# A change to a kernel

A Trainium2 kernel in raw Bass. Each change is traced through the code before it is run; then its result is given, and at the end why.

## The inputs

From the reference program:

~~~python
D_MODEL = 1024
BATCH = 1
SEQ = 256
DEPTH = 1
MEM_LEN = 256
EPS = 1e-6
LRU_WIDTH = 512
LRU_BLOCKS = 8
LRU_BLOCK = LRU_WIDTH // LRU_BLOCKS
CONV_WIDTH = 4
LRU_C = 8.0
MLA_HEADS = 8
QK_NOPE = 64
QK_ROPE = 32
QK_HEAD = QK_NOPE + QK_ROPE
V_DIM = 64
Q_LORA = 256
KV_LORA = 128
MLA_WIDTH = MLA_HEADS * V_DIM
ROPE_THETA = 10000.0
Q_BLOCK = 128
MIX_WIDTH = LRU_WIDTH + MLA_WIDTH
OFF_Y = LRU_WIDTH
OFF_CQ = 2 * LRU_WIDTH
OFF_CKV = OFF_CQ + Q_LORA
OFF_KR = OFF_CKV + KV_LORA
IN_COLS = OFF_KR + QK_ROPE
MEM_HEADS = 4
MEM_HEAD_DIM = 128
MEM_WIDTH = MEM_HEADS * MEM_HEAD_DIM
D_FF = 2816
FFN_CONV = 3
DEPTH_2 = 2
HEAD_DIM = 64
N_ATTN_HEADS = D_MODEL // HEAD_DIM
N_DIFF_HEADS = N_ATTN_HEADS // 4
DIL_GROUPS = ((128, 1), (512, 4), (2048, 16))
HEADS_PER_DIL = (N_ATTN_HEADS - N_DIFF_HEADS) // len(DIL_GROUPS)
N_DIL_HEADS = HEADS_PER_DIL * len(DIL_GROUPS)
DIL_WIDTH = N_DIL_HEADS * HEAD_DIM
DIFF_QK_DIM = HEAD_DIM // 2
DIFF_V_WIDTH = N_DIFF_HEADS * HEAD_DIM
def setup_inputs(seed=0):
    out = dict(first_inputs(seed))
    for name, value in second_inputs(seed + 1).items():
        if name != "x":
            out[name + "_2"] = value
    return out
def setup_inputs(seed=0):
    import zlib
    import numpy as np
    out = dict(_drawn_inputs(seed))
    spreads = {}
    factors = {'lru_b_a': 8.0,
     'lru_b_i': 8.0,
     'mem_attn_norm': 6.776,
     'mem_norm': 3.802,
     'mem_q_norm': 3.429,
     'mem_k_norm': 3.421,
     'ffn_conv_b': 3.707,
     'attn_norm_2': 2.848,
     'dil_q_gain_2': 8.0,
     'dil_k_gain_2': 8.0,
     'diff_q_gain_2': 8.0,
     'diff_k_gain_2': 5.434,
     'diff_lambda_q2_2': 6.539,
     'diff_lambda_k2_2': 2.824,
     'diff_out_gain_2': 24.886,
     'hgrn_norm_2': 33.785,
     'hgrn_out_gain_2': 109.476,
     'ffn_norm_2': 8.0,
     'moe_norm_2': 7.232}
    for name, (base, spread) in spreads.items():
        noise = np.random.default_rng([zlib.crc32(name.encode()), seed]).standard_normal(out[name].shape)
        drawn = base * np.exp(spread * noise) if base else spread * noise
        out[name] = __import__('jax').numpy.asarray(drawn.astype(out[name].dtype))
    for name, factor in factors.items():
        out[name] = (out[name] * factor).astype(out[name].dtype)
    return out
~~~

## The kernel

This version passes the check below. Parts that the changes do not touch are left out, as marked.

~~~python
import math
import numpy as np
import concourse.bass as bass
from concourse import mybir
F32 = mybir.dt.float32
I32 = mybir.dt.int32
U32 = mybir.dt.uint32
ALU = mybir.AluOpType
ACT = mybir.ActivationFunctionType
AX = mybir.AxisListType.X
P = 128
S = 256
WORK = 13312
TT = S // P
D = 1024
KD = D // P
EPS = 1e-6
HALF = 512
# ... lines 19 to 22 left out
LC = LRU_W // P
Q_LORA, KV_LORA, ROPE = 256, 128, 32
HEADS, NOPE, QK, VD = 8, 64, 96, 64
# ... lines 26 to 29 left out
DIL_HEADS = 12
DIFF_HEADS = 4
HG_HEADS, CHUNK = 8, 64
NE, FE = 8, 3584
ECH = FE // HALF
E_UNITS = 6 * ECH
LAM_INIT = 0.8 - 0.6 * math.exp(-0.3 * 0)
FAR = 1.0e32
def offsets(sizes):
    at, out = 0, {}
# ... lines 40 to 58 left out
UNITS_AT, N_FIXED = offsets([("w_in", 4), ("w_in_tail", 2), ("w_mem_kv", 4), ("w_uq", 1), ("w_ukv", 1), ("w_out", 4),
                             ("w_mem_q", 2), ("w_mem_o", 2), ("w_up", FT), ("w_down", FT // 2), ("attn_w_in", 12),
                             ("attn_w_out", 4), ("ffn_gate_up", FT), ("ffn_w_down", FT // 2), ("hgrn_w_in", 16),
                             ("hgrn_w_out", 4)])
# ... lines 63 to 66 left out
for _c in range(ECH + 1):
    if _c < ECH:
        EXPERT_ORDER += [("gate", _c, 0), ("gate", _c, 1), ("up", _c, 0), ("up", _c, 1)]
# ... lines 70 to 78 stand in the diff
    def sb(name, shape, dt=F32):
# ... lines 80 to 85 left out
    hTh = sb("hTh", [KD, S], F32R)
    hTl = sb("hTl", [KD, S], F32R)
    hP = nc.alloc_sbuf_tensor_at("hP", [P, KD, S], F32, offset=hT_at)
    xn = sb("xn", [TT, D])
# ... lines 90 to 97 left out
    work_r = nc.alloc_sbuf_tensor_at("work_r", [P, WORK], F32R, offset=work_at)
    work_b = nc.alloc_sbuf_tensor_at("work_b", [P, 2 * WORK], mybir.dt.bfloat16, offset=work_at)
    ps = nc.alloc_psum_tensor("ps", [P, 8, HALF], F32)
# ... lines 101 to 105 left out
    def area(at, *shape, of=None):
        n = int(np.prod(shape))
        assert at + n <= WORK
        v = (work if of is None else of)[:, at:at + n]
        if len(shape) == 2:
            v = v.rearrange("p (a b) -> p a b", a=shape[0])
        if len(shape) == 3:
            v = v.rearrange("p (a b c) -> p a b c", a=shape[0], b=shape[1])
        return v
    def const(name, n, at=0):
        return consts[:, CONST[name] + at:CONST[name] + at + n]
    def col(name, c, n=1):
        return cols[:, COLS[name] + c:COLS[name] + c + n]
    def row(name, n):
        return rows[:, ROWS[name]:ROWS[name] + n]
# ... lines 121 to 123 left out
    SHARED = {
        "oT_hi": dict(mla=4, mem=2, attn=4, hgrn=4), "hid_hi": dict(ffn=FT, ffn2=FT), "hid": dict(ffn=FT, ffn2=FT),
        "att_scores": (16, 8, 20), "att_max": (16, 8, 20), "att_probs": (16, 8, 20),
        "att_transposed": (16, 8, 16), "att_probsT": (16, 8, 16), "att_weighted": (16, 8, 16), "att_out": (16, 8, 16),
# ... lines 128 to 135 stand in the diff
    for shared, parts in SHARED.items():
        start = 0
        for stage, n in (parts.items() if isinstance(parts, dict) else zip(("mla", "mem", "dil"), parts)):
            place[stage + "_" + shared] = (shared, start)
            start += n
    def sem(name):
        shared = place.get(name, (name, 0))[0]
        if shared not in sems:
            sems[shared] = nc.alloc_semaphore(shared)
        return sems[shared]
    def reached(name, value):
        return sem(name), value + place.get(name, (name, 0))[1]
# ... lines 148 to 181 left out
    aqk = [area(1024 * j, TT, HALF) for j in range(4)]
    av = [area(4096 + 512 * j, TT, 256) for j in range(4)]
# ... lines 184 to 195 stand in the diff
    kstT = hP[:, 0:4, :]
# ... lines 197 to 213 left out
    ssq, msum, std, rstd = tiny(16), tiny(16), tiny(16), tiny(16)
# ... lines 215 to 239 left out
    SCORE_BANK = (0, 1, 6)
    att = {}
    for s, at in ATT_AT.items():
        n = len(UNITS[s])
        att[s] = dict(s=[area(at + 256 * b, S) for b in range(3)], p=[area(at + 768 + 256 * b, S) for b in range(3)],
                      pT=[area(at + 1536 + 256 * b, S) for b in range(2)],
# ... lines 246 to 260 stand in the diff
    sp = {k: tiny(8) for k in ("a", "b", "c", "s", "s2", "p", "out")}
    lat = {k: tiny(4) for k in ("ssq", "ms", "std", "r")}
    osq = {k: tiny(2) for k in ("ssq", "ms", "std", "r")}
    heads_st = [sb(f"heads_st{i}", [64]) for i in range(3)]
# ... lines 265 to 269 left out
    attn_ms, attn_std = junk[:, 128:208], junk[:, 208:288]
# ... lines 271 to 282 left out
    def counted(ins, name, by=1):
# ... lines 284 to 286 left out
    def _(pe):
# ... lines 288 to 292 left out
        def split_product(out, terms, first=True, last=True, ready=None):
            for j, (sh, sl, mh, ml) in enumerate(terms):
                if ready is not None:
                    ready(j)
                nc.tensor.matmul(out, sh, mh, start=(first and j == 0), stop=False)
                nc.tensor.matmul(out, sh, ml, start=False, stop=False)
                ins = nc.tensor.matmul(out, sl, mh, start=False, stop=(last and j == len(terms) - 1))
            return ins
        def by_k(w, k, n):
            return [p[:, 0:k * n].rearrange("p (k n) -> p k n", k=k) for p in w]
        def accumulate(out, pairs, first=True, last=True):
# ... lines 304 to 372 left out
        def token_major(name, n0, srch, srcl, banks, width=HALF):
# ... lines 374 to 428 left out
        for t in range(TT):
            for h in range(2):
                ts, hs = slice(t * P, (t + 1) * P), slice(h * 384, (h + 1) * 384)
# ... lines 432 to 437 left out
        for t in range(TT):
            for h in range(2):
                ts, hs = slice(t * P, (t + 1) * P), slice(h * HALF, (h + 1) * HALF)
# ... lines 441 to 478 left out
        at_in, at_out = UNITS_AT["attn_w_in"], UNITS_AT["attn_w_out"]
# ... lines 480 to 501 stand in the diff
        def attn_turned(j):
            pe.wait_ge(*reached("attn_heads_normed", j + 1))
# ... lines 504 to 509 stand in the diff
                                                  aqk[j][:, t, 256 * i + c * P:256 * i + (c + 1) * P], ident)
                counted(ins, "attn_qkT_ps")
        def score(i):
            g, rs, c, _, _, _ = score_of(i)
            pe.wait_ge(*reached("attn_qkT", 2 * g + 2))
            if i > 0:
                pe.wait_ge(*reached("dil_att_read", i))
            nc.tensor.matmul(ps[:, S_BANK, 0:P], aqT[g][rs, c, 0:P], akT[g][rs, c, 0:P], start=True, stop=True)
# ... lines 518 to 529 stand in the diff
                ins = nc.tensor.transpose(ps[:, PT_BANK, b * P:(b + 1) * P], p[:, b * P:(b + 1) * P], ident)
            counted(ins, "dil_att_transposed")
        def weigh(j):
# ... lines 533 to 564 stand in the diff
            counted(ins, "attn_oT_ps")
        def attn_out(n, q):
# ... lines 567 to 575 stand in the diff
            if q == 3:
                release(at_out + n, "attn_x_change")
# ... lines 578 to 621 stand in the diff
                    lambda k: pe.wait_ge(*reached("ffn2_hid", k + 1)))
# ... lines 623 to 634 left out
        for half in range(2):
# ... lines 636 to 639 left out
            for h in range(4):
                for c in range(4):
                    q0 = 64 * (c % 2)
# ... lines 643 to 657 left out
            for c in range(4):
                q0, t = 64 * (c % 2), c // 2
# ... lines 660 to 693 left out
        before = const("before", P)
# ... lines 695 to 832 left out
    def _(act):
        A = nc.scalar.activation
        made = [0]
        def hi_to(m):
            for n in range(made[0], m):
                act.wait_ge(raw_loaded[n % RAW], 16 * (n // RAW + 1))
                if n >= SPLIT:
                    act.wait_ge(*released[n - SPLIT])
                A(wh[:, n % SPLIT, :], raw[:, n % RAW, :], ACT.Copy).then_inc(sem("hi_made"), 1)
            made[0] = max(made[0], m)
# ... lines 843 to 890 left out
        def oT_high(stage, groups, gain=1.0):
# ... lines 892 to 919 left out
        A(z, z, ACT.Sigmoid, scale=2.0 * math.sqrt(2.0 / math.pi)).then_inc(sem("gelu_sig"), 1)
# ... lines 921 to 988 left out
        for i in range(2):
            act.wait_ge(*reached("mla_head_ms", i + 1))
            A(heads_st[1][:, 16 * i:16 * i + 16], heads_st[0][:, 16 * i:16 * i + 16], ACT.Sqrt).then_inc(sem("mla_head_std"), 1)
        hi_to(UNITS_AT["w_ukv"] + 4)
        for g in range(8):
            act.wait_ge(*reached("mla_qkT_ps", g + 1))
            dst = (mqT if g < 4 else mkT)[0:QK, 2 * (g % 4):2 * (g % 4) + 2, :]
# ... lines 996 to 998 left out
        for t in range(TT):
# ... lines 1000 to 1004 left out
            A(junk[:, 0:HALF], mo[:, t, :], ACT.Square, accum_out=osq["ssq"][:, t:t + 1]).then_inc(sem("mla_ssq"), 1)
# ... lines 1006 to 1025 left out
        for f in range(FT + 2):
# ... lines 1027 to 1040 left out
            if f >= 2:
                j = f - 2
                act.wait_ge(*reached("ffn_product", j + 1))
                A(hidh[:, j, :], sg[j % 4], ACT.Copy).then_inc(sem("ffn_hid_hi"), 1)
        hi_to(UNITS_AT["attn_w_in"] + 2)
# ... lines 1046 to 1076 stand in the diff
              accum_out=dsum[:, n + 1:n + 2]).then_inc(sem("dil_att_probs"), 1)
        def turned(j):
            act.wait_ge(*reached("dil_att_transposed", j + 1))
# ... lines 1080 to 1140 stand in the diff
        for f in range(FT + 1):
# ... lines 1142 to 1145 left out
            if f >= 1:
                j = f - 1
                act.wait_ge(*reached("ffn2_gated_read", j + 1))
                A(hidh[:, j, :], sg[j % 4], ACT.Copy).then_inc(sem("ffn2_hid_hi"), 1)
        hi_to(UNITS_AT["hgrn_w_in"] + 2)
        A(rh[:], col("moe_w_router_2", 0, KD * NE), ACT.Copy).then_inc(sem("router_hi"), 1)
# ... lines 1152 to 1170 left out
        for g in range(24):
# ... lines 1172 to 1187 left out
            else:
                A(gv[:, g % 2, ((g - 20) // 2) * HALF:((g - 20) // 2 + 1) * HALF], ps[:, g % 8, :],
                  ACT.Copy).then_inc(sem("hgrn_in_read"), 1)
            if g % 2 == 1:
                hi_to(UNITS_AT["hgrn_w_in"] + (g // 2 if g < 16 else g - 8) + 4)
        for half in range(2):
# ... lines 1194 to 1205 left out
            for b in range(2):
                act.wait_ge(*reached("hgrn_o", 16 * (half + 1)))
                for t in range(TT):
                    dst = xn[:, t, (4 * half + 2 * b) * P:(4 * half + 2 * b + 2) * P].rearrange("p (a v) -> p a v", a=2)
# ... lines 1210 to 1273 left out
    def _(dve):
        V = nc.vector
        steps = [0]
        def step(ins):
            ins.then_inc(sem("vector_step"), 1)
            steps[0] += 1
            dve.wait_ge(*reached("vector_step", steps[0]))
# ... lines 1281 to 1283 left out
        def lo_to(m):
            for n in range(made[0], m):
                dve.wait_ge(sem("hi_made"), n + 1)
                V.tensor_tensor(wl[:, n % SPLIT, :], raw[:, n % RAW, :], wh[:, n % SPLIT, :].bitcast(F32),
                                ALU.subtract).then_inc(sem("lo_made"), 1)
            made[0] = max(made[0], m)
        def oT_low(stage, groups, gain=1.0):
# ... lines 1291 to 1348 left out
                        step(V.scalar_tensor_tensor(out=s, in0=u["dist"], scalar=-u["slope"], in1=src, op0=ALU.mult,
                                                    op1=ALU.add))
# ... lines 1351 to 1399 left out
        step(V.scalar_tensor_tensor(out=sp["p"], in0=sp["p"], scalar=1.0, in1=sp["s"], op0=ALU.add, op1=ALU.mult))
        step(V.tensor_scalar(sp["c"], sp["c"], 0.0, -8.0, ALU.max, ALU.mult))
        V.scalar_tensor_tensor(out=sp["out"], in0=sp["p"], scalar=-16.0, in1=sp["c"], op0=ALU.mult,
                               op1=ALU.add).then_inc(sem("softplus"), 1)
# ... lines 1404 to 1451 left out
        ins = V.reciprocal(ri[1][:, 2, :], ri[1][:, 0, :])
# ... lines 1453 to 1459 left out
        V.tensor_scalar(lat["ms"][:, 0:2], lat["ssq"][:, 0:2], 1.0 / Q_LORA, EPS, ALU.mult, ALU.add)
        step(V.tensor_scalar(lat["ms"][:, 2:4], lat["ssq"][:, 2:4], 1.0 / KV_LORA, EPS, ALU.mult, ALU.add))
# ... lines 1462 to 1486 left out
        turn = 2.0 * math.pi
# ... lines 1488 to 1546 left out
        V.tensor_scalar(osq["ms"], osq["ssq"], 1.0 / HALF, EPS, ALU.mult, ALU.add).then_inc(sem("mla_ms"), 1)
# ... lines 1548 to 1551 left out
        for c in range(LC):
            dve.wait_ge(*reached("mla_oT_hi", 2 * (c // 2) + 2))
            V.scalar_tensor_tensor(out=hTl[:, LC + c, :], in0=ps[:, c // 2, (c % 2) * S:(c % 2) * S + S],
                                   scalar=col("mla_out_norm", c), in1=hTh[:, LC + c, :].bitcast(F32), op0=ALU.mult,
                                   op1=ALU.subtract).then_inc(sem("mla_oT"), 1)
# ... lines 1557 to 1566 left out
        def low_hidden(stage, j):
            dve.wait_ge(*reached(stage + "_hid_hi", j + 1))
            V.tensor_tensor(hidl[:, j, :], sg[j % 4], hidh[:, j, :].bitcast(F32), ALU.subtract).then_inc(sem(stage + "_hid"), 1)
        norm("ffn_norm", UNITS_AT["w_up"] + 3)
        for f in range(FT + 2):
            if f < FT:
                dve.wait_ge(*reached("ffn_centre", f + 1))
                lo_to(UNITS_AT["w_up"] + f + 4)
                for tap in range(2):
                    for i in range(2):
                        w = col("ffn_conv_w", tap * 2 * 2 * FT + f + i * FT)
                        y, src = cv[f % 4][i], ps[:, f % 4, i * S:(i + 1) * S]
# ... lines 1579 to 1592 left out
        residual("ffn_x_change", 14, UNITS_AT["attn_w_in"])
# ... lines 1594 to 1607 stand in the diff
            V.tensor_scalar(m3[:, :, 0:n // 2], m3[:, :, 0:n // 2], 1.0, EPS * w, ALU.mult, ALU.add)
            V.tensor_scalar(m3[:, :, n // 2:n], m3[:, :, n // 2:n], 1.0 / w, EPS, ALU.mult,
                            ALU.add).then_inc(sem("attn_head_ms"), 1)
        def head_scale(j):
            w, n, ms, sd = head_parts(j)
            dve.wait_ge(*reached("attn_head_std", j + 1))
            step(V.reciprocal(ms, sd))
            heads = aqk[j].rearrange("p t (a b) -> p (t a) b", b=w)
            V.tensor_tensor(heads, heads, ms.unsqueeze(2).to_broadcast([P, TT * n, w]),
                            ALU.mult).then_inc(sem("attn_heads_normed"), 1)
        def biased(i):
            _, _, _, dist, slope, n = score_of(i)
            s = asc[i % 2]
            dve.wait_ge(*reached("dil_att_scores", i + 1))
            if i >= 2:
                dve.wait_ge(*reached("dil_att_probs", i - 1))
            V.scalar_tensor_tensor(out=s, in0=dist, scalar=-slope, in1=ps[:, S_BANK, 0:DIST_W], op0=ALU.mult,
                                   op1=ALU.add).then_inc(sem("dil_att_read"), 1)
# ... lines 1626 to 1646 stand in the diff
                p0, p1 = apr[2 * (h % 2)], apr[2 * (h % 2) + 1]
                V.scalar_tensor_tensor(out=p0[:, 0:P], in0=p1[:, 0:P], scalar=i4[:, 2:3], in1=p0[:, 0:P], op0=ALU.mult,
                                       op1=ALU.add)
                V.scalar_tensor_tensor(out=p0[:, P:], in0=p1[:, P:], scalar=i4[:, 3:4], in1=p0[:, P:], op0=ALU.mult,
# ... lines 1651 to 1666 stand in the diff
            al = alpha[:, 0].rearrange("p (g x) -> p g x", g=3)
# ... lines 1668 to 1670 left out
            V.tensor_tensor(al, a2[:, 0:1].to_broadcast([P, 3, 8]), nm, ALU.subtract).then_inc(sem("alpha_diff"), 1)
        def dilated_mixed():
            sm = dsum[:, 0:24].rearrange("p (g x) -> p g x", g=3)
# ... lines 1674 to 1748 stand in the diff
        for f in range(FT + 1):
# ... lines 1750 to 1759 left out
        V.tensor_tensor(rl[:], col("moe_w_router_2", 0, KD * NE), rh[:].bitcast(F32), ALU.subtract).then_inc(sem("router_lo"), 1)
        V.tensor_tensor(lbs["d"], col("hgrn_lb_logits_2", 8, 8), col("hgrn_lb_logits_2", 0, 8),
                        ALU.subtract).then_inc(sem("lb_diff"), 1)
# ... lines 1763 to 1778 left out
        at = UNITS_AT["hgrn_w_in"]
# ... lines 1780 to 1787 left out
        def factors(half, step_):
            hs = slice(4 * half, 4 * half + 4)
            b16 = chunks(gB[:, hs, :])
            if step_ == 0:
                if half == 1:
                    dve.wait_ge(*reached("hgrn_factors", 4))
                V.tensor_tensor(chunks(gD[:]), b16, b16[:, :, CHUNK // 2:CHUNK // 2 + 1].to_broadcast([P, 16, CHUNK]),
                                ALU.subtract).then_inc(sem("hgrn_d1"), 1)
            if step_ == 1:
                dve.wait_ge(*reached("hgrn_eq", 4 * half + 1))
                V.tensor_tensor(gQ[:], gQ[:], gq[:, hs, :], ALU.mult).then_inc(sem("hgrn_factors"), 1)
                dve.wait_ge(*reached("hgrn_eq", 4 * half + 2))
                V.tensor_tensor(gK[:], gK[:], gk[:, hs, :], ALU.mult).then_inc(sem("hgrn_factors"), 1)
                dve.wait_ge(*reached("hgrn_factors", 4 * half + 2))
                dve.wait_ge(*reached("hgrn_eq", 4 * half + 3))
                V.tensor_tensor(gq[:, hs, :], gq[:, hs, :], gD[:], ALU.mult).then_inc(sem("hgrn_factors"), 1)
# ... lines 1804 to 1810 left out
        def out_norm(half, step_):
            o = xn[:, :, half * HALF:(half + 1) * HALF]
            heads = o.rearrange("p t (h v) -> p t h v", v=P)
            st = [h[:, 8 * half:8 * half + 8] for h in heads_st]
# ... lines 1815 to 1891 left out
        step(V.scalar_tensor_tensor(out=tmp, in0=tmp, scalar=1.0, in1=sel, op0=ALU.add, op1=ALU.mult))
# ... lines 1893 to 1980 left out
def constants():
    c = np.zeros((P, N_CONST), np.float32)
    def put(name, v):
        v = np.asarray(v, np.float32).reshape(P, -1)
        c[:, CONST[name]:CONST[name] + v.shape[1]] = v
# ... lines 1986 to 1994 left out
    dist = []
# ... lines 1996 to 2006 left out
def lay_out(a):
# ... lines 2008 to 2014 left out
        elif name in ("mla_q_norm", "mla_k_norm"):
# ... lines 2016 to 2025 left out
    def put(n, m):
        units[n, :, 0:m.shape[1]] = m
# ... lines 2028 to 2030 left out
    def by_halves(at, w, width=HALF):
# ... lines 2032 to 2034 left out
    def by_rows(at, w):
        for j in range(w.shape[0] // S):
            put(at + j, k_tiles(w[j * S:(j + 1) * S]))
    U = UNITS_AT
# ... lines 2039 to 2048 left out
    for name, gate, up in (("w_up", w_up[:, :D_FF], w_up[:, D_FF:]),
                           ("ffn_gate_up", f["ffn_w_gate_2"][0], f["ffn_w_up_2"][0])):
        for j in range(FT):
            cut = slice(P * j, P * (j + 1))
            put(U[name] + j, k_tiles(np.concatenate([gate[:, cut], up[:, cut]], axis=1)))
# ... lines 2054 to 2064 stand in the diff
    by_halves(U["hgrn_w_in"] + 12, f["hgrn_w_in_2"][0][:, 2 * D:3 * D])
    by_rows(U["hgrn_w_out"], f["hgrn_w_out_2"][0])
# ... lines 2067 to 2099 left out
~~~

## The check

Each version is built for the chip and then run in the instruction-level simulator with its race detector on. The run must end, and the outputs must be finite and agree with the reference within bounds. A version can fail by a data race, a semaphore race, a deadlock, NaN or inf, wrong values, a read of memory that it has not written, or a refusal by the build. The simulator fills memory that was never written with NaN and refuses most reads of bytes that still belong to an earlier tile.

## Change 1, to the kernel above

~~~diff
--- before.py
+++ after.py
@@ -70,9 +70,6 @@
     if _c > 0:
         EXPERT_ORDER += [("down", _c - 1, 0), ("down", _c - 1, 1)]
 UNIT_OF = {u: j for j, u in enumerate(EXPERT_ORDER)}
-ATTN_PIECES = (((0, 0), (0, 1), (1, 0), (1, 1), (2, 0)),
-               ((2, 1), (3, 0), (3, 1), (4, 0), (4, 1), (5, 1)),
-               ((5, 0), (6, 0), (6, 1), (7, 0), (7, 1)))
 DIL_SLOPES = [2.0 ** (-8.0 * (h + 1) / 16) for h in range(16)]
 NORMS = ["attn_norm", "mem_norm", "mem_attn_norm", "ffn_norm", "attn_norm_2", "ffn_norm_2", "hgrn_norm_2", "moe_norm_2"]
 def build(nc, units_d, consts_d, cols_d, rows_d, moe_gain_d, lru_w_d, x_d, mem_d, pos_d, out_d):
@@ -128,8 +125,8 @@
         "qkT_ps": dict(mla=8, mem=4, attn=8), "qkT": dict(mla=8, mem=8, attn=8),
         "oT_ps": dict(mla=2, mem=2, attn=4, hgrn=4), "oT": dict(mla=4, mem=2, attn=4, hgrn=4),
         "x_change": dict(mixer=7, memory=5, ffn=14, attn=7, ffn2=14, hgrn=7),
-        "ms": dict(lru=1, latent=1, mem_k=1, mla_head=2, mla=1, mem_q=1, attn_head=4, diff=1, hgrn=2),
-        "std": dict(lru=1, latent=1, mem_k=1, mla_head=2, mla=1, mem_q=1, attn_head=4, diff=1, hgrn=2),
+        "ms": dict(lru=1, latent=1, mem_k=1, mla_head=2, mla=1, mem_q=1, attn_head=4, hgrn=2),
+        "std": dict(lru=1, latent=1, mem_k=1, mla_head=2, mla=1, mem_q=1, attn_head=4, hgrn=2),
         "gu": dict(ffn=FT, ffn2=FT), "gated_sigmoid": dict(ffn=FT, ffn2=FT), "gated_read": dict(ffn=FT, ffn2=FT),
     }
     place = {}
@@ -184,12 +181,15 @@
     aqT = [area(6144 + 1024 * j, 2, S) for j in range(4)]
     akT = [area(6656 + 1024 * j, 2, S) for j in range(4)]
     DIST_W = P + S
+    ATTN_STATS = ((48, 32), (0, 16), (16, 16), (32, 16))
     asc = [area(10240 + DIST_W * b, DIST_W) for b in range(2)]
     apr = [area(11008 + DIST_W * b, DIST_W) for b in range(4)]
     apT = [area(12544 + DIST_W * b, DIST_W) for b in range(2)]
-    asq = [area(9216, 1024), area(9216, 1024), area(9216, 1024), area(0, 1024)]
-    dsq = area(1024, 512)
+    asq = [area(9216, 1024), area(9216, 1024), area(9216, 1024), area(1024, 1024)]
+    dsq = area(9216, 512)
     S_BANK, PT_BANK, O_BANK, QT_BANKS = 4, 5, 6, (7, 3)
+    oTh = [area(0, 2, S, of=work_r)] + [hTh[:, 2 * g:2 * g + 2, :] for g in range(3)]
+    oTl = [area(512, 2, S, of=work_r)] + [hTl[:, 2 * g:2 * g + 2, :] for g in range(3)]
     gq, gk, gB = area(0, HG_HEADS, S), area(2048, HG_HEADS, S), area(4096, HG_HEADS, S)
     gv, gg = area(6144, TT, D), area(8192, TT, D)
     gD, gQ, gK = area(10240, 4, S), area(11264, 4, S), area(12288, 4, S)
@@ -246,15 +246,16 @@
                       nmax=tiny(n), sum=tiny(n), inv=tiny(n))
     dnmax, dsum, dinv = tiny(40), tiny(40), tiny(16)
     def score_of(i):
-        if i < DIL_HEADS:
-            g, hh = i // 4, i % 4
-            b = 64 * (hh % 2)
-            return g, slice(b, b + 64), hh // 2, const("dist", DIST_W, g * DIST_W), DIL_SLOPES[i], 2 * i
-        c = i - DIL_HEADS
-        b = 32 * (c % 4)
-        return 3, slice(b, b + 32), c // 4, const("dist", DIST_W, 3 * DIST_W), DIL_SLOPES[DIL_HEADS + c // 2], 24 + 2 * c
+        if i < 8:
+            b = 32 * (i % 4)
+            return 0, slice(b, b + 32), i // 4, const("dist", DIST_W, 3 * DIST_W), DIL_SLOPES[DIL_HEADS + i // 2], 24 + 2 * i
+        h = i - 8
+        g, hh = h // 4, h % 4
+        b = 64 * (hh % 2)
+        return g + 1, slice(b, b + 64), hh // 2, const("dist", DIST_W, g * DIST_W), DIL_SLOPES[h], 2 * h
     def value_of(j):
-        return (j // 4, j % 4, slice(64 * j, 64 * j + 64))
+        c = 64 * (j + DIL_HEADS if j < DIFF_HEADS else j - DIFF_HEADS)
+        return j // 4, j % 4, slice(c, c + 64)
     lam4 = tiny(8)
     warm = tiny(1)
     mla_gain = tiny(2)
@@ -480,22 +481,21 @@
         def attn_in(j, u, t):
             n = at_in + 3 * j + u
             hi, lo = unit(n)
-            o = 0
-            for k, part in ATTN_PIECES[u]:
-                width = (HALF, 256)[part]
-                out = (ps[:, t, :], ps[:, 2, 256 * t:256 * t + 256])[part]
+            width, ks = (256, range(KD)) if u == 2 else (HALF, range(4 * u, 4 * u + 4))
+            out = ps[:, 2, 256 * t:256 * t + 256] if u == 2 else ps[:, t, :]
+            if j > 0 and u == 0:
+                pe.wait_ge(*reached("attn_in_read", 3 * (j - 1) + 1 + t))
+            if j > 0 and u == 2 and t == 0:
+                pe.wait_ge(*reached("attn_in_read", 3 * j))
+            ts = slice(t * P, (t + 1) * P)
+            for i, k in enumerate(ks):
                 tile_ready(k)
-                if k == 0 and j > 0 and not (part == 1 and t == 1):
-                    pe.wait_ge(*reached("attn_in_read", 3 * (j - 1) + (3 if t == 1 else 1 + part)))
-                ts = slice(t * P, (t + 1) * P)
-                first, last = k == 0 and (part == 0 or t == 0), k == KD - 1
-                shared = part == 1
-                nc.tensor.matmul(out, hTh[:, k, ts], hi[:, o:o + width], start=first, stop=False, skip_group_check=shared)
-                nc.tensor.matmul(out, hTh[:, k, ts], lo[:, o:o + width], start=False, stop=False, skip_group_check=shared)
-                ins = nc.tensor.matmul(out, hTl[:, k, ts], hi[:, o:o + width], start=False, stop=last,
-                                       skip_group_check=shared)
-                o += width
-            if t == 1 or u == 2:
+                o = slice(width * i, width * (i + 1))
+                first, last = k == 0 and not (u == 2 and t == 1), k == KD - 1
+                nc.tensor.matmul(out, hTh[:, k, ts], hi[:, o], start=first, stop=False, skip_group_check=u == 2)
+                nc.tensor.matmul(out, hTh[:, k, ts], lo[:, o], start=False, stop=False, skip_group_check=u == 2)
+                ins = nc.tensor.matmul(out, hTl[:, k, ts], hi[:, o], start=False, stop=last, skip_group_check=u == 2)
+            if t == 1 or u == 1:
                 counted(ins, "attn_in")
             if t == 1:
                 release(n, "attn_in")
@@ -504,6 +504,8 @@
             for i in range(2):
                 if j > 0:
                     pe.wait_ge(*reached("attn_qkT", 2 * j - 1 + i))
+                if i == 0 and j == 2:
+                    pe.wait_ge(*reached("attn_oT", 1))
                 for c in range(2):
                     for t in range(TT):
                         ins = nc.tensor.transpose(ps[:, QT_BANKS[i], (2 * c + t) * P:(2 * c + t + 1) * P],
@@ -518,12 +520,12 @@
             counted(nc.tensor.matmul(ps[:, S_BANK, P:P + S], aqT[g][rs, c, P:S], akT[g][rs, c, :], start=True, stop=True),
                     "dil_att_scores")
         def turn(j):
-            if j < DIL_HEADS:
-                pe.wait_ge(*reached("dil_att_probs", j + 1))
+            if j < DIFF_HEADS:
+                pe.wait_ge(*reached("diff_combined", j + 1))
+                p = apr[2 * (j % 2)]
+            else:
+                pe.wait_ge(*reached("dil_att_probs", j + 5))
                 p = apr[j % 4]
-            else:
-                pe.wait_ge(*reached("diff_combined", j - DIL_HEADS + 1))
-                p = apr[2 * (j % 2)]
             if j > 0:
                 pe.wait_ge(*reached("dil_att_probsT", j))
             for b in range(3):
@@ -533,32 +535,34 @@
             g, h, _ = value_of(j)
             vs = slice(64 * h, 64 * h + 64)
             pT = apT[j % 2]
+            pe.wait_ge(*reached("attn_in_read", 3 * g + 3))
             pe.wait_ge(*reached("dil_att_probsT", j + 1))
             if j > 0:
                 pe.wait_ge(*reached("dil_att_out", j))
             accumulate(ps[:, O_BANK, 0:64], [(pT[:, 0:P], av[g][:, 0, vs])])
             counted(accumulate(ps[:, O_BANK, 64:P], [(pT[:, P:2 * P], av[g][:, 0, vs]), (pT[:, 2 * P:], av[g][:, 1, vs])]),
                     "dil_att_weighted")
+        def diff_tick(k):
+            if k < 8:
+                score(k)
+            if k >= 3 and k % 2 == 1:
+                turn((k - 3) // 2)
+            if k >= 4 and k % 2 == 0:
+                weigh((k - 4) // 2)
         def dil_tick(i):
             if i < DIL_HEADS:
-                score(i)
+                score(8 + i)
             if 0 <= i - 1 < DIL_HEADS:
-                turn(i - 1)
+                turn(DIFF_HEADS + i - 1)
             if 0 <= i - 2 < DIL_HEADS:
-                weigh(i - 2)
-        def diff_tick(k):
-            if k < 8:
-                score(DIL_HEADS + k)
-            if k >= 3 and k % 2 == 1:
-                turn(DIL_HEADS + (k - 3) // 2)
-            if k >= 4 and k % 2 == 0:
-                weigh(DIL_HEADS + (k - 4) // 2)
-        def attn_oT(g):
-            pe.wait_ge(*reached("attn_mixed", 1 if g < 3 else 2))
-            pe.wait_ge(*reached("attn_qkT", 8))
-            if g > 0:
-                pe.wait_ge(*reached("attn_oT", g))
-            for c in (2 * g, 2 * g + 1):
+                weigh(DIFF_HEADS + i - 2)
+        def attn_oT(n):
+            pe.wait_ge(*reached("attn_mixed", n + 1))
+            pe.wait_ge(*reached("attn_qkT", 4 if n == 0 else 8))
+            if n > 0:
+                pe.wait_ge(*reached("attn_oT", n))
+            c0 = (6, 0, 2, 4)[n]
+            for c in (c0, c0 + 1):
                 for t in range(TT):
                     ins = nc.tensor.transpose(ps[:, QT_BANKS[0], (c % 2) * S + t * P:(c % 2) * S + (t + 1) * P],
                                               xn[:, t, c * P:(c + 1) * P], ident)
@@ -567,9 +571,13 @@
             w = by_k(unit(at_out + n), 2, D)
             t, h = q // 2, q % 2
             ts, hs = slice(t * P, (t + 1) * P), slice(h * HALF, (h + 1) * HALF)
-            pe.wait_ge(*reached("attn_in_read", 12))
+            c0 = (6, 0, 2, 4)[n]
+            if n == 0 and q < 3:
+                pe.wait_ge(*reached("attn_in_read", 10 + q))
+            if n == 0 and q == 3:
+                pe.wait_ge(*reached("attn_qkT", 8))
             pe.wait_ge(*reached("attn_oT", n + 1))
-            ins = split_product(ps[:, q, :], [(hTh[:, 2 * n + k, ts], hTl[:, 2 * n + k, ts], w[0][:, k, hs], w[1][:, k, hs])
+            ins = split_product(ps[:, q, :], [(oTh[n][:, k, ts], oTl[n][:, k, ts], w[0][:, k, hs], w[1][:, k, hs])
                                               for k in range(2)], first=(n == 0), last=(n == 3))
             if n == 3 or q == 3:
                 counted(ins, "attn_x_change")
@@ -578,44 +586,62 @@
         for u in range(3):
             for t in range(TT):
                 attn_in(0, u, t)
-        for j in range(1, 4):
-            attn_in(j, 0, 0)
-            if j > 1:
-                dil_tick(4 * (j - 1) - 1)
-            attn_in(j, 0, 1)
-            attn_in(j, 1, 0)
-            attn_turned(j - 1)
-            attn_in(j, 1, 1)
-            dil_tick(4 * (j - 1))
-            attn_in(j, 2, 0)
-            dil_tick(4 * (j - 1) + 1)
-            attn_in(j, 2, 1)
-            dil_tick(4 * (j - 1) + 2)
-        for i in range(11, 14):
-            dil_tick(i)
+        attn_in(1, 0, 0)
+        attn_in(1, 0, 1)
+        attn_turned(0)
+        diff_tick(0)
+        attn_in(1, 1, 0)
+        diff_tick(1)
+        diff_tick(2)
+        attn_in(1, 1, 1)
+        diff_tick(3)
+        attn_in(1, 2, 0)
+        diff_tick(4)
+        diff_tick(5)
+        attn_in(1, 2, 1)
+        diff_tick(6)
+        attn_in(2, 0, 0)
+        diff_tick(7)
+        diff_tick(8)
+        attn_in(2, 0, 1)
+        diff_tick(9)
+        attn_turned(1)
+        attn_in(2, 1, 0)
+        diff_tick(10)
+        dil_tick(0)
+        attn_in(2, 1, 1)
+        dil_tick(1)
+        attn_in(2, 2, 0)
+        dil_tick(2)
+        attn_in(2, 2, 1)
+        dil_tick(3)
+        attn_in(3, 0, 0)
+        attn_oT(0)
+        attn_in(3, 0, 1)
+        attn_turned(2)
+        attn_in(3, 1, 0)
+        dil_tick(4)
+        attn_in(3, 1, 1)
+        dil_tick(5)
+        attn_in(3, 2, 0)
+        dil_tick(6)
+        attn_in(3, 2, 1)
+        dil_tick(7)
         attn_turned(3)
-        diff_tick(0)
-        diff_tick(1)
-        attn_oT(0)
         attn_out(0, 0)
-        for q in range(1, 4):
-            diff_tick(q + 1)
-            attn_out(0, q)
-        diff_tick(5)
-        attn_oT(1)
-        attn_out(1, 0)
-        for q in range(1, 4):
-            diff_tick(q + 5)
-            attn_out(1, q)
-        diff_tick(9)
-        attn_oT(2)
-        attn_out(2, 0)
-        diff_tick(10)
-        for q in range(1, 4):
-            attn_out(2, q)
-        attn_oT(3)
-        for q in range(4):
-            attn_out(3, q)
+        dil_tick(8)
+        attn_out(0, 1)
+        dil_tick(9)
+        attn_out(0, 2)
+        dil_tick(10)
+        attn_out(0, 3)
+        dil_tick(11)
+        dil_tick(12)
+        dil_tick(13)
+        for n in range(1, 4):
+            attn_oT(n)
+            for q in range(4):
+                attn_out(n, q)
         norm("ffn_norm_2")
         gated("ffn2", UNITS_AT["ffn_gate_up"])
         project_out("ffn2_x_change", UNITS_AT["ffn_w_down"], FT, hidh, hidl,
@@ -1046,31 +1072,27 @@
         norm("attn_norm_2", UNITS_AT["attn_w_in"] + 3)
         at = UNITS_AT["attn_w_in"]
         def attn_copied(j, part):
-            act.wait_ge(*reached("attn_in", 4 * j + (3 if part == 0 else 4)))
-            if part == 1:
+            act.wait_ge(*reached("attn_in", 4 * j + 2 + part))
+            if part == 2:
                 src, dst = ps[:, 2, :].rearrange("p (t c) -> p t c", t=TT), av[j]
             else:
-                src, dst = ps[:, part // 2, :], aqk[j][:, part // 2, :]
+                src, dst = ps[:, part, :], aqk[j][:, part, :]
             A(dst, src, ACT.Copy).then_inc(sem("attn_in_read"), 1)
         def attn_head_std(j):
-            o, n = 16 * j, (16, 16, 16, 32)[j]
+            o, n = ATTN_STATS[j]
             act.wait_ge(*reached("attn_head_ms", j + 1))
             A(attn_std[:, o:o + n], attn_ms[:, o:o + n], ACT.Sqrt).then_inc(sem("attn_head_std"), 1)
         def attn_turned(j):
             for i, m in enumerate((aqT, akT)):
                 act.wait_ge(*reached("attn_qkT_ps", 2 * j + i + 1))
-                gain = (("dil_q_gain_2", "dil_k_gain_2"), ("diff_q_gain_2", "diff_k_gain_2"))[j // 3][i]
+                gain = (("dil_q_gain_2", "dil_k_gain_2"), ("diff_q_gain_2", "diff_k_gain_2"))[j == 0][i]
                 A(m[j], ps[:, QT_BANKS[i], :].rearrange("p (a b) -> p a b", a=2), ACT.Identity,
                   scale=col(gain, 0)).then_inc(sem("attn_qkT"), 1)
         def exponentials(i):
             _, _, _, _, _, n = score_of(i)
             act.wait_ge(*reached("dil_att_max", i + 1))
-            if 4 <= i < DIL_HEADS:
-                act.wait_ge(*reached("dil_att_transposed", i - 3))
-            if i >= DIL_HEADS + 4:
-                act.wait_ge(*reached("dil_att_transposed", DIL_HEADS + (i - DIL_HEADS - 4) // 2 + 1))
-            elif i >= DIL_HEADS:
-                act.wait_ge(*reached("dil_att_transposed", DIL_HEADS))
+            if i >= 4:
+                act.wait_ge(*reached("dil_att_transposed", (i - 4) // 2 + 1 if i < 8 else max(4, i - 7)))
             p, s = apr[i % 4], asc[i % 2]
             A(p[:, 0:P], s[:, 0:P], ACT.Exp, bias=dnmax[:, n:n + 1], accum_out=dsum[:, n:n + 1])
             A(p[:, P:], s[:, P:], ACT.Exp, bias=dnmax[:, n + 1:n + 2],
@@ -1080,61 +1102,81 @@
             if j >= 2:
                 act.wait_ge(*reached("dil_att_weighted", j - 1))
             A(apT[j % 2][:], ps[:, PT_BANK, 0:DIST_W], ACT.Copy).then_inc(sem("dil_att_probsT"), 1)
+        def diff_tick(k):
+            if k >= 3 and k % 2 == 1:
+                turned((k - 3) // 2)
+            if k < 8:
+                exponentials(k)
         def dil_tick(i):
             if 0 <= i - 1 < DIL_HEADS:
-                turned(i - 1)
+                turned(DIFF_HEADS + i - 1)
             if i < DIL_HEADS:
-                exponentials(i)
-        def diff_tick(k):
-            if k >= 3 and k % 2 == 1:
-                turned(DIL_HEADS + (k - 3) // 2)
-            if k < 8:
-                exponentials(DIL_HEADS + k)
-        def attn_oT_high(g):
-            act.wait_ge(*reached("attn_oT_ps", g + 1))
-            A(hTh[:, 2 * g:2 * g + 2, :], ps[:, QT_BANKS[0], :].rearrange("p (a b) -> p a b", a=2),
-              ACT.Copy).then_inc(sem("attn_oT_hi"), 1)
+                exponentials(8 + i)
+        def attn_oT_high(n):
+            act.wait_ge(*reached("attn_oT_ps", n + 1))
+            A(oTh[n], ps[:, QT_BANKS[0], :].rearrange("p (a b) -> p a b", a=2), ACT.Copy).then_inc(sem("attn_oT_hi"), 1)
+        hi_to(at + 4)
+        attn_copied(0, 0)
+        attn_copied(0, 1)
         hi_to(at + 5)
-        for part in range(3):
-            attn_copied(0, part)
-        hi_to(at + 6)
+        attn_copied(0, 2)
         attn_head_std(0)
         act.wait_ge(*reached("lam_dots", 2))
         A(lam4[:, 2:4], lam4[:, 0:2], ACT.Exp).then_inc(sem("lam_exps"), 1)
-        for j in range(1, 4):
-            if j > 1:
-                dil_tick(4 * (j - 1) - 1)
-            hi_to(at + 3 * j + 4)
-            attn_turned(j - 1)
-            dil_tick(4 * (j - 1))
-            hi_to(at + 3 * j + 5)
-            attn_copied(j, 0)
-            dil_tick(4 * (j - 1) + 1)
-            attn_copied(j, 1)
-            attn_copied(j, 2)
-            hi_to(at + 3 * j + 6)
-            dil_tick(4 * (j - 1) + 2)
-            if j < 3:
-                attn_head_std(j)
-        dil_tick(11)
+        hi_to(at + 6)
+        attn_turned(0)
+        diff_tick(0)
+        hi_to(at + 7)
+        diff_tick(1)
+        diff_tick(2)
+        attn_copied(1, 0)
+        attn_copied(1, 1)
+        diff_tick(3)
+        hi_to(at + 8)
+        diff_tick(4)
+        diff_tick(5)
+        attn_copied(1, 2)
+        attn_head_std(1)
+        diff_tick(6)
+        hi_to(at + 9)
+        diff_tick(7)
+        diff_tick(8)
+        diff_tick(9)
+        attn_turned(1)
+        dil_tick(0)
+        hi_to(at + 10)
+        attn_copied(2, 0)
+        attn_copied(2, 1)
+        dil_tick(1)
+        dil_tick(2)
+        hi_to(at + 11)
+        act.wait_ge(*reached("diff_ms", 1))
+        A(heads_st[1][:, 48:56], heads_st[0][:, 48:56], ACT.Sqrt).then_inc(sem("diff_std"), 1)
+        attn_copied(2, 2)
+        attn_head_std(2)
+        dil_tick(3)
+        attn_oT_high(0)
+        hi_to(at + 12)
+        attn_turned(2)
+        dil_tick(4)
+        attn_copied(3, 0)
+        attn_copied(3, 1)
+        hi_to(at + 13)
+        dil_tick(5)
         attn_head_std(3)
-        dil_tick(12)
+        dil_tick(6)
+        attn_copied(3, 2)
+        hi_to(at + 14)
+        dil_tick(7)
+        attn_turned(3)
+        for i in range(8, 13):
+            dil_tick(i)
         act.wait_ge(*reached("alpha_diff", 1))
         A(alpha[:, 0], alpha[:, 0], ACT.Exp).then_inc(sem("alpha_exp"), 1)
-        attn_turned(3)
-        diff_tick(0)
-        diff_tick(1)
-        attn_oT_high(0)
-        for k in range(2, 6):
-            diff_tick(k)
-        hi_to(UNITS_AT["attn_w_out"] + 4)
+        hi_to(at + 15)
         attn_oT_high(1)
-        for k in range(6, 10):
-            diff_tick(k)
-        hi_to(UNITS_AT["ffn_gate_up"] + 1)
+        hi_to(at + 16)
         attn_oT_high(2)
-        act.wait_ge(*reached("diff_ms", 1))
-        A(heads_st[1][:, 48:56], heads_st[0][:, 48:56], ACT.Sqrt).then_inc(sem("diff_std"), 1)
         attn_oT_high(3)
         hi_to(UNITS_AT["ffn_gate_up"] + 2)
         norm("ffn_norm_2", UNITS_AT["ffn_gate_up"] + 3)
@@ -1594,14 +1636,13 @@
         norm("attn_norm_2", UNITS_AT["attn_w_in"] + 3)
         at = UNITS_AT["attn_w_in"]
         def head_parts(j):
-            w = 64 if j < 3 else 32
-            n = HALF // w
-            ms, sd = [b[:, 16 * j:16 * j + TT * n] for b in (attn_ms, attn_std)]
-            return w, n, ms, sd
+            w = 64 if j > 0 else 32
+            o, n = ATTN_STATS[j]
+            return w, HALF // w, attn_ms[:, o:o + n], attn_std[:, o:o + n]
         def head_squares(j):
             w, n, ms, _ = head_parts(j)
             flat = aqk[j].rearrange("p t c -> p (t c)")
-            dve.wait_ge(*reached("attn_in_read", 3 * j + 3))
+            dve.wait_ge(*reached("attn_in_read", 3 * j + 2))
             step(V.tensor_tensor(asq[j], flat, flat, ALU.mult))
             step(V.tensor_reduce(ms, asq[j].rearrange("p (a b) -> p a b", b=w), AX, ALU.add))
             m3 = ms.rearrange("p (t a) -> p t a", t=TT)
@@ -1626,21 +1667,14 @@
             dve.wait_ge(*reached("dil_att_read", i + 1))
             V.reduce_max(dnmax[:, n:n + 1], s[:, 0:P], AX, negate=True)
             V.reduce_max(dnmax[:, n + 1:n + 2], s[:, P:], AX, negate=True).then_inc(sem("dil_att_max"), 1)
-        def dil_tick(i):
-            if i < DIL_HEADS:
-                biased(i)
-            if 0 <= i - 2 < DIL_HEADS:
-                _, _, cs = value_of(i - 2)
-                dve.wait_ge(*reached("dil_att_weighted", i - 1))
-                V.tensor_copy(xn[:, :, cs], ps[:, O_BANK, 0:P].rearrange("p (t c) -> p t c", t=TT)).then_inc(sem("dil_att_out"), 1)
         def diff_tick(k):
             if k < 8:
-                biased(DIL_HEADS + k)
+                biased(k)
             if k >= 2 and k % 2 == 0 and k < 10:
                 h = (k - 2) // 2
                 n = 24 + 4 * h
                 i4 = dinv[:, 4 * h:4 * h + 4]
-                dve.wait_ge(*reached("dil_att_probs", DIL_HEADS + 2 * h + 2))
+                dve.wait_ge(*reached("dil_att_probs", 2 * h + 2))
                 step(V.reciprocal(i4, dsum[:, n:n + 4]))
                 step(V.scalar_tensor_tensor(out=i4[:, 2:4], in0=i4[:, 2:4], scalar=lam4[:, 4:5], in1=dsum[:, n:n + 2],
                                             op0=ALU.mult, op1=ALU.mult))
@@ -1651,16 +1685,42 @@
                                        op1=ALU.add).then_inc(sem("diff_combined"), 1)
             if k >= 4 and k % 2 == 0:
                 h = (k - 4) // 2
-                _, _, cs = value_of(DIL_HEADS + h)
-                dve.wait_ge(*reached("dil_att_weighted", DIL_HEADS + h + 1))
+                _, _, cs = value_of(h)
+                dve.wait_ge(*reached("dil_att_weighted", h + 1))
                 for t in range(TT):
                     ins = V.tensor_scalar(xn[:, t, cs], ps[:, O_BANK, 64 * t:64 * t + 64], dinv[:, 4 * h + t:4 * h + t + 1],
                                           None, ALU.mult)
                 ins.then_inc(sem("dil_att_out"), 1)
-        def attn_oT_low(g):
-            dve.wait_ge(*reached("attn_oT_hi", g + 1))
-            V.tensor_tensor(hTl[:, 2 * g:2 * g + 2, :], ps[:, QT_BANKS[0], :].rearrange("p (a b) -> p a b", a=2),
-                            hTh[:, 2 * g:2 * g + 2, :].bitcast(F32), ALU.subtract).then_inc(sem("attn_oT"), 1)
+        def dil_tick(i):
+            if i < DIL_HEADS:
+                biased(8 + i)
+            if 0 <= i - 2 < DIL_HEADS:
+                j = DIFF_HEADS + i - 2
+                _, _, cs = value_of(j)
+                dve.wait_ge(*reached("dil_att_weighted", j + 1))
+                V.tensor_copy(xn[:, :, cs], ps[:, O_BANK, 0:P].rearrange("p (t c) -> p t c", t=TT)).then_inc(sem("dil_att_out"), 1)
+        def diff_normed():
+            fo = xn[:, :, 768:1024]
+            dve.wait_ge(*reached("dil_att_out", DIFF_HEADS))
+            step(V.tensor_tensor(dsq.rearrange("p (a b) -> p a b", a=TT), fo, fo, ALU.mult))
+            st = [h[:, 48:56] for h in heads_st]
+            step(V.tensor_reduce(st[0], dsq.rearrange("p (a b) -> p a b", a=8), AX, ALU.add))
+            k2 = (1.0 - LAM_INIT) ** 2
+            V.tensor_scalar(st[0], st[0], 1.0 / (64 * k2), EPS / k2, ALU.mult, ALU.add).then_inc(sem("diff_ms"), 1)
+        def diff_scaled():
+            fo = xn[:, :, 768:1024]
+            st = [h[:, 48:56] for h in heads_st]
+            dve.wait_ge(*reached("diff_std", 1))
+            step(V.reciprocal(st[2], st[1]))
+            for t in range(TT):
+                o = fo[:, t, :].rearrange("p (h v) -> p h v", v=64)
+                step(V.tensor_tensor(o, o, st[2][:, 4 * t:4 * t + 4].unsqueeze(2).to_broadcast([P, 4, 64]), ALU.mult))
+                ins = V.tensor_tensor(o, o, row("diff_out_gain_2", 64).unsqueeze(1).to_broadcast([P, 4, 64]), ALU.mult)
+            ins.then_inc(sem("attn_mixed"), 1)
+        def attn_oT_low(n):
+            dve.wait_ge(*reached("attn_oT_hi", n + 1))
+            V.tensor_tensor(oTl[n], ps[:, QT_BANKS[0], :].rearrange("p (a b) -> p a b", a=2),
+                            oTh[n].bitcast(F32), ALU.subtract).then_inc(sem("attn_oT"), 1)
         def dilated_weights():
             settle()
             nm = dnmax[:, 0:24].rearrange("p (g x) -> p g x", g=3)
@@ -1674,75 +1734,76 @@
             al = alpha[:, 0].rearrange("p (g x) -> p g x", g=3)
             a2 = alpha[:, 1].rearrange("p (g x) -> p g x", g=3)
             dve.wait_ge(*reached("alpha_exp", 1))
-            dve.wait_ge(*reached("dil_att_out", DIL_HEADS))
             step(V.tensor_tensor(a2, al, sm, ALU.mult))
             step(V.tensor_tensor(a2[:, 0], a2[:, 0], a2[:, 1], ALU.add))
             step(V.tensor_tensor(a2[:, 0], a2[:, 0], a2[:, 2], ALU.add))
             step(V.reciprocal(a2[:, 0], a2[:, 0]))
             step(V.tensor_tensor(al, al, a2[:, 0:1].to_broadcast([P, 3, 8]), ALU.mult))
             af = alpha[:, 0].rearrange("p (h t) -> p t h", t=TT)
-            for t in range(TT):
-                o = xn[:, t, 0:768].rearrange("p (h v) -> p h v", v=64)
-                ins = V.tensor_tensor(o, o, af[:, t, :].unsqueeze(2).to_broadcast([P, 12, 64]), ALU.mult)
-            ins.then_inc(sem("attn_mixed"), 1)
+            for g in range(3):
+                dve.wait_ge(*reached("dil_att_out", DIFF_HEADS + 4 * g + 4))
+                for t in range(TT):
+                    o = xn[:, t, 256 * g:256 * g + 256].rearrange("p (h v) -> p h v", v=64)
+                    ins = V.tensor_tensor(o, o, af[:, t, 4 * g:4 * g + 4].unsqueeze(2).to_broadcast([P, 4, 64]), ALU.mult)
+                ins.then_inc(sem("attn_mixed"), 1)
         dve.wait_ge(*reached("late_params", 32))
         for i in range(2):
             step(V.tensor_tensor(junk[:, 0:32], row(f"diff_lambda_q{i + 1}_2", 32), row(f"diff_lambda_k{i + 1}_2", 32), ALU.mult))
             V.tensor_reduce(lam4[:, i:i + 1], junk[:, 0:32], AX, ALU.add).then_inc(sem("lam_dots"), 1)
             dve.wait_ge(*reached("lam_dots", i + 1))
+        lo_to(at + 4)
+        head_squares(0)
         lo_to(at + 5)
-        head_squares(0)
-        lo_to(at + 6)
         head_scale(0)
         dve.wait_ge(*reached("lam_exps", 1))
         step(V.tensor_tensor(lam4[:, 4:5], lam4[:, 3:4], lam4[:, 2:3], ALU.subtract))
         step(V.tensor_scalar(lam4[:, 4:5], lam4[:, 4:5], LAM_INIT, None, ALU.subtract))
-        for j in range(1, 4):
-            if j > 1:
-                dil_tick(4 * (j - 1) - 1)
-            lo_to(at + 3 * j + 4)
-            dil_tick(4 * (j - 1))
-            lo_to(at + 3 * j + 5)
-            dil_tick(4 * (j - 1) + 1)
-            dil_tick(4 * (j - 1) + 2)
-            if j < 3:
-                head_squares(j)
-                lo_to(at + 3 * j + 6)
-                head_scale(j)
-        dil_tick(11)
+        lo_to(at + 6)
+        diff_tick(0)
+        lo_to(at + 7)
+        diff_tick(1)
+        diff_tick(2)
+        diff_tick(3)
+        head_squares(1)
+        lo_to(at + 8)
+        diff_tick(4)
+        diff_tick(5)
+        head_scale(1)
+        diff_tick(6)
+        lo_to(at + 9)
+        diff_tick(7)
+        diff_tick(8)
+        diff_tick(9)
+        diff_tick(10)
+        dil_tick(0)
+        lo_to(at + 10)
+        diff_normed()
+        dil_tick(1)
+        head_squares(2)
+        dil_tick(2)
+        lo_to(at + 11)
+        diff_scaled()
+        head_scale(2)
+        dil_tick(3)
+        attn_oT_low(0)
+        lo_to(at + 12)
+        dil_tick(4)
         head_squares(3)
-        lo_to(at + 15)
+        lo_to(at + 13)
+        dil_tick(5)
+        head_scale(3)
+        dil_tick(6)
+        lo_to(at + 14)
+        for i in range(7, 12):
+            dil_tick(i)
         dilated_weights()
         dil_tick(12)
-        head_scale(3)
         dil_tick(13)
         dilated_mixed()
-        diff_tick(0)
-        diff_tick(1)
-        attn_oT_low(0)
-        for k in range(2, 6):
-            diff_tick(k)
-        lo_to(UNITS_AT["attn_w_out"] + 4)
+        lo_to(at + 15)
         attn_oT_low(1)
-        for k in range(6, 10):
-            diff_tick(k)
+        lo_to(at + 16)
         attn_oT_low(2)
-        diff_tick(10)
-        fo = xn[:, :, 768:1024]
-        sqv = dsq.rearrange("p (a b) -> p a b", a=TT)
-        dve.wait_ge(*reached("dil_att_out", 16))
-        step(V.tensor_tensor(sqv, fo, fo, ALU.mult))
-        st = [h[:, 48:56] for h in heads_st]
-        step(V.tensor_reduce(st[0], dsq.rearrange("p (a b) -> p a b", a=8), AX, ALU.add))
-        k2 = (1.0 - LAM_INIT) ** 2
-        V.tensor_scalar(st[0], st[0], 1.0 / (64 * k2), EPS / k2, ALU.mult, ALU.add).then_inc(sem("diff_ms"), 1)
-        dve.wait_ge(*reached("diff_std", 1))
-        step(V.reciprocal(st[2], st[1]))
-        for t in range(TT):
-            o = fo[:, t, :].rearrange("p (h v) -> p h v", v=64)
-            step(V.tensor_tensor(o, o, st[2][:, 4 * t:4 * t + 4].unsqueeze(2).to_broadcast([P, 4, 64]), ALU.mult))
-            ins = V.tensor_tensor(o, o, row("diff_out_gain_2", 64).unsqueeze(1).to_broadcast([P, 4, 64]), ALU.mult)
-        ins.then_inc(sem("attn_mixed"), 1)
         attn_oT_low(3)
         residual("attn_x_change", 7, UNITS_AT["ffn_gate_up"], 0)
         norm("ffn_norm_2", UNITS_AT["ffn_gate_up"] + 3)
@@ -2054,11 +2115,12 @@
     by_rows(U["w_down"], f["w_down"][0])
     w_attn = f["attn_w_in_2"][0].reshape(KD, P, -1)
     for j in range(4):
-        q0, k0, v0 = (256 * j, 768 + 256 * j, 1536 + 256 * j) if j < 3 else (2304, 2560, 2816)
-        part = (np.concatenate([w_attn[:, :, q0:q0 + 256], w_attn[:, :, k0:k0 + 256]], axis=2), w_attn[:, :, v0:v0 + 256])
-        for u, pieces in enumerate(ATTN_PIECES):
-            put(U["attn_w_in"] + 3 * j + u, np.concatenate([part[i][k] for k, i in pieces], axis=1))
-    by_rows(U["attn_w_out"], f["attn_w_out_2"][0])
+        q0, k0, v0 = (256 * j - 256, 512 + 256 * j, 1280 + 256 * j) if j > 0 else (2304, 2560, 2816)
+        qk = np.concatenate([w_attn[:, :, q0:q0 + 256], w_attn[:, :, k0:k0 + 256]], axis=2)
+        for u in range(2):
+            put(U["attn_w_in"] + 3 * j + u, np.concatenate([qk[k] for k in range(4 * u, 4 * u + 4)], axis=1))
+        put(U["attn_w_in"] + 3 * j + 2, np.concatenate([w_attn[k, :, v0:v0 + 256] for k in range(KD)], axis=1))
+    by_rows(U["attn_w_out"], np.roll(f["attn_w_out_2"][0], S, axis=0))
     by_rows(U["ffn_w_down"], f["ffn_w_down_2"][0])
     by_columns(U["hgrn_w_in"], f["hgrn_w_in_2"][0][:, 0:2 * D])
     by_halves(U["hgrn_w_in"] + 8, f["hgrn_w_in_2"][0][:, 3 * D:])
~~~

### Trace

1. Hunks in order.
- `ATTN_PIECES` goes; `ms`/`std` lose `diff=1`, so `diff_ms` and `diff_std` get their own semaphores.
- `ATTN_STATS` is added; `asq[3]` moves to 1024, `dsq` to 9216; `oTh`/`oTl` are added, entry 0 in work 0..1023, the others in hTh/hTl.
- `score_of`/`value_of` put the differential heads first.
- PE: `attn_in` is recut (u=0,1: four k of 512; u=2: eight k of 256); waits in `turn`, `weigh`, `attn_oT`, `attn_out` change; the schedule is new.
- ACT and DVE: copies, exponentials and schedules change; `diff_normed`/`diff_scaled` are split out; `attn_mixed` counts 4.
- Host: units are repacked and `attn_w_out` rolled by 256 rows.

2. Packing. Units 0 and 1 hold 4×512 and unit 2 holds 8×256 columns, 2048 each, and `o = slice(width * i, width * (i + 1))` reads them alike. For j=1, q0=0, k0=768, v0=1536; for j=0 the columns are 2304, 2560, 2816. `np.roll(..., S, axis=0)` puts rows 768..1023 in output unit 0, matching `c0 = (6, 0, 2, 4)[n]`. `value_of(0)` gives column 768 and `value_of(4)` column 0. Values land where the weights expect them.

3. PSUM accumulation. Banks 0 and 1 get `start` at k=0 in u=0 and stop at k=7 in u=1; the work in between uses banks 3 to 7. In bank 2, t=0 starts and t=1 does not. The Trainium skill's PSUM page says a starting matmul clears the written-bits of its whole bank in the quadrants written, so t=1's first matmul overwrites its clear columns and later ones add. All 128 partitions are covered.

4. Counts of `attn_in`: `if t == 1 or u == 1` gives 4j+1 at (0,1), 4j+2 at (1,0), 4j+3 at (1,1), 4j+4 at (2,1). `attn_copied` waits for `4 * j + 2 + part`: bank 0, bank 1, bank 2 complete. Refills wait for 3(j-1)+1+t, and for 3j on bank 2: exactly the preceding copy. `head_squares` needs only 3j+2, as v is not in `aqk`; `weigh` gained the v wait, `3 * g + 3`.

5. Is `apr` overwritten early? For i=4,5 the wait is transposed 1; for 6,7 it is 2; for 8..11 it is 4; for i=12 it is 5, the head whose score was 8. `turn(4)` waits for probs 9 and reads `apr[0]`, where score 8 went. For i=19 the wait is 12: j=11, score 15, buffer 3. The odd buffers of a pair are read by the combine, which precedes that transpose through `diff_combined`. Each reuse waits for its real last reader.

6. Work overlaps. `oTh[0]`, `oTl[0]` cover aqk[0]; their writers wait for `attn_oT_ps` 1, issued on PE after `attn_turned(0)` read it. `asq[3]` at 1024..2047 is aqk[1]: DVE reaches `head_squares(3)` after `dil_tick(4)`, whose `dil_att_scores` 13 comes from `score(12)`, behind `attn_turned(1)` on PE. It misses `oTh[0]`/`oTl[0]`, still needed by `attn_out(0, q)`. `dsq` lies on aqT[3], which ACT fills only after `attn_heads_normed` 4, later on DVE. `asq[2]` comes after `diff_normed`, whose reduction is inside `step`. hTh chunks 0..5 are rewritten only after `attn_oT_ps` 2, behind every `attn_in`. No live bytes are lost.

7. Bank 7 has two users. `attn_oT(0)` waits for `attn_qkT` 4, covering the q read of group 1. `attn_turned(2)` adds `attn_oT` 1, so the DVE low read is over. `attn_oT(1)` waits for 8, and each later one for the previous low part. `attn_out(0, q)` on banks 0, 1, 2 waits for reads 10, 11, 12; bank 3 waits for `attn_qkT` 8, the k copy from bank 3. The Trainium skill asks that PSUM be guarded by bank across engines; these waits do so.

8. Could weight slots deadlock? SPLIT is not printed. Two is excluded: in the passing code ACT made unit at+8 before `dil_tick(2)`, and with two slots it would need `attn_in(2, 0, 1)`, which PE runs after `dil_tick(3)`, whose `turn(2)` needs those exponentials. So SPLIT is at least 3; three is the tightest.
 - Unit at+6 needs (1,0,1): nothing before it waits for `hi_to(at + 7)`.
 - at+7 needs (1,1,1), behind score 2; its `dil_att_read` 2 comes from DVE `diff_tick(1)`, after `lo_to(at + 7)`. ACT has passed that.
 - at+8 needs (1,2,1), behind score 5 and `turn(1)`; ACT `diff_tick(5)` precedes `hi_to(at + 9)`.
 - at+9 needs (2,0,1), behind `weigh(2)`; ACT `diff_tick(7)` supplies probsT 3.
 - at+10 needs (2,1,1), behind score 8; at+11 needs (2,2,1), behind `weigh(4)`, probsT 5 already from ACT `dil_tick(1)`.
 - at+12 needs (3,0,1), behind `attn_oT(0)`; at+13 needs (3,1,1), behind `dil_tick(4)`.
 - at+14 needs (3,2,1) and at+15 needs `attn_out(0, 3)`, both before the late output transposes.
All are satisfiable.

9. Three queues, first trips. PE `attn_turned(0)` needs `head_scale(0)`, whose std comes after copy (0,2), needing only PE's first six pieces. Score 0 waits for qkT 2. DVE `diff_tick(2)` needs probs 2 from ACT `diff_tick(1)`; `turn(0)` on PE `diff_tick(3)` needs that combine. ACT copies (1,0), (1,1) need counts 6 and 7, issued before PE `diff_tick(3)`. No circle.

10. Middle trip. DVE `diff_tick(10)` gives out 4; `diff_normed` gives `diff_ms` 1. ACT takes it after `hi_to(at + 11)`, reachable through dil ticks 1 and 2. DVE between them needs score 9, score 10 and `dil_att_weighted` 5, which PE issues in `dil_tick(2)` after (2,2,0) with lo at+9. Then `diff_scaled` gives `attn_mixed` 1, PE `attn_oT(0)` runs, and ACT `attn_oT_high(0)`, DVE `attn_oT_low(0)` follow in place.

11. Last trip. ACT `dil_tick(12)` turns head 15, then waits for `alpha_diff`, which DVE raises after `dil_tick(11)`. DVE `dil_tick(12)`, `dil_tick(13)` need weighted 15 and 16 from PE, the latter fed by that turn. `dilated_mixed` waits for alpha_exp and out 8, 12, 16, bringing mixed to 4. The removed earlier wait for out 12 is replaced by these. `attn_x_change` is still 3+4=7.

12. Statistics: (48,32), (0,16), (16,16), (32,16) fill 80 columns, the width of `attn_ms`. `[j == 0]` picks the diff gains. `hgrn` shifts by one in `ms`/`std` on both sides, as both use `reached`. The F32R views have fp32 width, with ACT and DVE writing SBUF: legal operands.

13. Weighing. No step leaves an unordered access, a cycle or a misplaced value. The riskiest new access is the bank 7 transpose in `attn_oT(0)` between two head turns, closed by `attn_qkT` 4 before it and `if i == 0 and j == 2: pe.wait_ge(*reached("attn_oT", 1))` after it. Unprinted helpers (`unit`, `release`, `tile_ready`) leave some doubt. The forecast is a pass.

Verdict before the run: it passes the check (chance of passing: 88 in 100).

### Result

The version passed the check. It also gave the right result on a Trainium2 chip.

## Why change 1 passed

A near version deadlocked:

~~~text
DeadlockException: Deadlock detected!
simulate(): machine quiescent with 16 timeline(s) still parked — deadlock:
  Core 0: ACT waits for PE, PE waits for ACT.
  The program has branches, so an instruction said to be still to come may never run.
  Core 0: ACT is stuck at I-8546 (Activation, kernel.py:1117): oT_ps (Sem140) is 4 and must be >= 5. PE I-2928 (Matmult, kernel.py:567) would add 1, but comes 3 instructions after I-2925, where PE is stuck; 7 more instructions would add to it.
[cut]
~~~

From that version to this one:

~~~diff
--- before.py
+++ after.py
@@ -505,5 +505,5 @@
                 if j > 0:
                     pe.wait_ge(*reached("attn_qkT", 2 * j - 1 + i))
-                if i == 0 and j == 3:
+                if i == 0 and j == 2:
                     pe.wait_ge(*reached("attn_oT", 1))
                 for c in range(2):
@@ -559,5 +559,5 @@
         def attn_oT(n):
             pe.wait_ge(*reached("attn_mixed", n + 1))
-            pe.wait_ge(*reached("attn_qkT", 6 if n == 0 else 8))
+            pe.wait_ge(*reached("attn_qkT", 4 if n == 0 else 8))
             if n > 0:
                 pe.wait_ge(*reached("attn_oT", n))
~~~

The tightest place is bank 7 (`QT_BANKS[0]`), which the head turns and the output transposes share, with `attn_oT(0)` now issued between `attn_turned(1)` and `attn_turned(2)` on PE. Two lines hold it. `pe.wait_ge(*reached("attn_qkT", 4 if n == 0 else 8))` asks only for the copies of groups 0 and 1, whose transposes PE has already issued. `if i == 0 and j == 2:` then keeps group 2's q transposes off bank 7 until `attn_oT` 1, when DVE has read it.

The near version asked for 6. Copies 5 and 6 come from ACT's `attn_turned(2)`, fed by PE's `attn_turned(2)`, and each queue issues that after its own `attn_oT(0)` or `attn_oT_high(0)` step. So PE could not pass its wait, and ACT waited for the transposes.

The message agrees. `oT_ps` starts at 2+2=4 for this stage and ACT needs 5. The Matmult that would add 1 is the fourth of four transposes, 3 after the stuck I-2925. The rule comes from the code: a queue cannot wait for a count that only its own later instructions make possible.

With 4 but still `j == 3`, group 2 could likely overwrite bank 7 before DVE's low read; not run.

The trace in hindsight. The forecast was right. Step 7 decided it: it puts `attn_qkT` 4 before `attn_oT(0)` and `attn_oT` 1 before `attn_turned(2)`, the two lines that differ from the near version. Step 10 follows the same stretch across the queues, and step 13 names these lines as the riskiest. Step 8 works without the printed SPLIT; its lower bound of three recounts from the old schedule, and the result agrees that the slots suffice. The pass also settles, for the check, the doubt in step 13 over the unprinted `unit`, `release` and `tile_ready`; the chip gave the right result too.

To carry over. When a transpose into a shared PSUM bank moves earlier among other users of that bank, recount its wait so that it names only copies fed by instructions already issued on its queue, and move the wait that protects its readers to the next user of the bank.
